# A change to a kernel

A Trainium2 kernel in raw Bass. Each change is traced through the code before it is run; then its result is given, and at the end why.

## The inputs

From the reference program:

~~~python
D_MODEL = 1024
BATCH = 1
SEQ = 256
DEPTH = 2
GRID_W = 64
HEAD_DIM = 64
A_Q_HEADS = 8
A_KV_HEADS = 2
A_GROUP = A_Q_HEADS // A_KV_HEADS
B_HEADS = 4
B_V_DIM = 2 * HEAD_DIM
A_WIDTH = A_Q_HEADS * HEAD_DIM
B_WIDTH = B_HEADS * B_V_DIM
A_Q_COLS = A_Q_HEADS * HEAD_DIM
A_KV_COLS = A_KV_HEADS * HEAD_DIM
B_QK_COLS = 2 * B_HEADS * HEAD_DIM
B_V_COLS = B_HEADS * B_V_DIM
IN_COLS = A_Q_COLS + 2 * A_KV_COLS + 2 * B_QK_COLS + B_V_COLS
N_BRANCH = 2
D_FF = 2816
Q_BLOCK = 128
ROPE_THETA = 10000.0
ROPE_AXIS_DIM = HEAD_DIM // 2
N_ADA = 9
EPS = 1e-6
CTX_LEN = 256
MIX_HALF = D_MODEL // 2
RET_HEADS = 4
RET_DV = MIX_HALF // RET_HEADS
RET_DK = RET_DV // 2
RET_DECAY_BASE = 5
GLA_HEADS = 4
GLA_DV = MIX_HALF // GLA_HEADS
GLA_DK = GLA_DV // 2
GLA_GATE_RANK = 16
GLA_GATE_TAU = 16.0
SCAN_CHUNK = 64
RET_QK = RET_HEADS * RET_DK
RET_V = RET_HEADS * RET_DV
GLA_QK = GLA_HEADS * GLA_DK
GLA_V = GLA_HEADS * GLA_DV
ATT_HEAD_DIM = 64
ATT_Q_HEADS = D_MODEL // ATT_HEAD_DIM
def setup_inputs(seed=0):
    out = dict(first_inputs(seed))
    for name, value in second_inputs(seed + 1).items():
        if name != "x":
            out[name + "_2"] = value
    return out
def setup_inputs(seed=0):
    import zlib
    import numpy as np
    out = dict(_drawn_inputs(seed))
    spreads = {}
    factors = {'ada_b': 4.479,
     'norm_g': 7.278,
     'qk_g': 8.0,
     'lam_p': 8.0,
     'subln_g': 8.0,
     'b_gate': 24.742,
     'final_g': 2.777,
     'ev_gla_gk_b_2': 8.0,
     'ev_gla_norm_g_2': 91.068,
     'od_sink_2': 34.157,
     'ev_ret_theta_2': 6.468}
    for name, (base, spread) in spreads.items():
        noise = np.random.default_rng([zlib.crc32(name.encode()), seed]).standard_normal(out[name].shape)
        drawn = base * np.exp(spread * noise) if base else spread * noise
        out[name] = __import__('jax').numpy.asarray(drawn.astype(out[name].dtype))
    for name, factor in factors.items():
        out[name] = (out[name] * factor).astype(out[name].dtype)
    return out
~~~

## The kernel

This version passes the check below. Parts that the changes do not touch are left out, as marked.

~~~python
from contextlib import ExitStack
import numpy as np
import concourse.bass as bass
from concourse import mybir
F32 = mybir.dt.float32
F32R = mybir.dt.float32r
ALU = mybir.AluOpType
ACT = mybir.ActivationFunctionType
AX_X = mybir.AxisListType.X
P = 128
T = 256
D = 1024
KB = D // P
CH = 2048
RING = 3
# ... lines 16 to 20 left out
SCALE = 0.125
# ... lines 22 to 26 left out
    ones = np.ones((P, P))
# ... lines 28 to 69 left out
        self.sem, self.name, self.book, self.count = sem, name, book, 0
    def next(self, key):
        self.count += 1
        self.book[self.name, key] = self.count
        return 1
# ... lines 75 to 78 left out
    def at(self, key):
        if self.book["known"]:
            return self.book[self.name, key]
        return 1
def program(nc, A, out_ap, book):
    ctx = ExitStack()
    with ctx:
# ... lines 86 to 94 left out
        xhi = sb("xhi", [P, KB, T], F32R)
# ... lines 96 to 98 left out
        hid = sb("hid", [P, 3, 2, T])
        resx = sb("resx", [P, KB, T])
        resc = sb("resc", [P, KB, T])
        nraw = sb("nraw", [P, KB, T])
# ... lines 103 to 110 left out
        R = ctx.enter_context(nc.psum_tensor("R", [P, 4, 512], F32))
        Y = ctx.enter_context(nc.psum_tensor("Y", [P, 4, 512], F32))
# ... lines 113 to 115 left out
        ident, ones = K("ident"), K("ones")
        eps6, eps5, one = K("cols")[:, 0:1], K("cols")[:, 1:2], K("cols")[:, 2:3]
        cos_sin = table[:, 0:2 * T].rearrange("p (a t) -> p a t", a=2)
        qk_table = table[:, 2 * T:4 * T].rearrange("p (a t) -> p a t", a=2)
        def part(at, blocks, width=T):
            return arena[:, at * 256:at * 256 + blocks * width].rearrange("p (b t) -> p b t", b=blocks)
# ... lines 122 to 156 left out
        def pc(name, k=0, n=1):
            a = row_at[name] + k
            return pcol[:, a:a + n]
# ... lines 160 to 167 left out
        def ec(name, k=0, n=None):
            a, w = ecol_at[name]
            return ecol[:, a + k:a + k + (w - k if n is None else n)]
        stat = ecol[:, 80:160]
# ... lines 172 to 175 left out
        MODS = {
            "start": ([ada(0, 0), ada(0, 1)], []),
            "F0": ([ada(0, 2)], [ada(0, v) for v in range(3, 8)]),
            "in0": ([ada(0, 8), ada(1, 0)], []),
            "F1": ([ada(1, 1)], [ada(1, v) for v in range(2, 7)]),
            "F2": ([ada(1, 7)], [wmod(0, v, 1) for v in range(5)]),
# ... lines 182 to 193 left out
        def mc(key, k=0, n=1):
            a = mod_col[key] * KB + k
            return mcol[:, a:a + n]
# ... lines 197 to 203 left out
        first, n = {}, 0
# ... lines 205 to 214 left out
        hi_done, lo_done, chunk_used = sem("hi_done"), sem("lo_done"), sem("chunk_used")
# ... lines 216 to 224 left out
        lrw_landed = signal("lrw_landed")
        out_landed = sem("out_landed")
        pe_out = signal("pe_out")
        act_out = signal("act_out")
        dve_out = signal("dve_out")
# ... lines 230 to 235 left out
        words = lambda ap: ap.rearrange("p b t -> p (b t)")
        rstd = hid[:, 2, 1, :]
        EVEN = {
# ... lines 239 to 251 left out
            "ki": [words(part(18 + i, 1)) for i in range(2)],
        }
        ODD = {
            "q": part(0, 8), "k": part(8, 2, 512), "v": part(12, 2, 512), "kdup": part(16, 4, 512),
# ... lines 256 to 261 stand in the diff
            sp.wait_ge(dve_out.sem, dve_out.at("rows_clear0"))
            for g, o, k, c0, w, src in rows:
                sp.dma_start(arena[o:o + k, g * P + c0:g * P + c0 + w], src).then_inc(param_landed, 16)
# ... lines 265 to 273 left out
            def load(n, src, i=0, shape=(8, 256)):
                if n >= RING or not isinstance(i, int):
                    sp.wait_ge(lo_done, START + n - RING + 1 + 6 * i)
                dst = stage[:, n % RING, :].rearrange("p (a b) -> p a b", a=shape[0])
                sp.dma_start(dst, src).then_inc(chunk_landed[n % RING], 16)
# ... lines 279 to 321 left out
                sp.wait_ge(dve_out.sem, dve_out.at(("even_free", which)))
                e = EVEN
                key = lrw_landed
                sp.dma_start(e["lrw"], A["ev_w_in_2"][0].rearrange("(k p) n -> p k n", p=P)[:, :, 3072:3104]).then_inc(key.sem, key.dma((which, 0)))
# ... lines 326 to 371 left out
        def _(pe):
# ... lines 373 to 385 left out
            def split_wait(key, q=3):
                pe.wait_ge(x_split.sem, x_split.at((key, q)))
            def first_chunk(n, bank, key):
                pe.wait_ge(lo_done, START + n + 1)
                for k in range(8):
                    if k % 2 == 0:
                        split_wait(key, k // 2)
                    for f in range(2):
                        last = product(bank[:, f * T:f * T + T], k * 256 + f * P, k, f,
                                       (xhi[:, k, :], xlo[:, k, :]), n % RING, k == 0 and f == 0, k == 7)
                last.then_inc(chunk_used, 1)
            def up_chunk(n, bank, i=0):
                pe.wait_ge(lo_done, START + n + 1 + 6 * i)
                for f in range(2):
                    for k in range(8):
                        last = product(bank[:, f * T:f * T + T], k * 256 + f * P, k, f,
                                       (xhi[:, k, :], xlo[:, k, :]), n % RING, k == 0, k == 7)
                last.then_inc(chunk_used, 1)
# ... lines 404 to 440 left out
            def zero_y():
                for b in range(4):
                    mm(Y[:, b, :], K("cols")[:, 3:4].to_broadcast([P, P]), base[:, 0:512], start=True, stop=False,
                       skip_group_check=True)
            def mlp(name):
                n, pr = first[name], pair0[name]
                def up(j, n, i=0):
# ... lines 448 to 451 left out
                    up_chunk(n, R[:, 0, :], i)
                def down(j, n, i=0):
# ... lines 454 to 460 stand in the diff
                        up(1 + j, n + 1 + 2 * j, b)
                        if j == 0 and m is not None:
# ... lines 463 to 467 left out
            def turn_mod(phase, m, i=0, banks=None):
                banks = R[:, 2:4, :] if banks is None else banks
                pe.wait_ge(mod_step, 8 * (m + 1) + 8 * i)
                if m > 0:
                    pe.wait_ge(mod_taken, m + i)
# ... lines 473 to 495 stand in the diff
            pe.wait_ge(param_landed, nparam)
            pe.wait_ge(dve_out.sem, dve_out.at("rows_clear"))
# ... lines 498 to 501 left out
            for s, (src, res) in enumerate(((arena[:, 2048:4096], resx), (nraw[:].rearrange("p b t -> p (b t)"), resc))):
# ... lines 503 to 508 left out
                pe.wait_ge(act_out.sem, act_out.at(("turned", s)))
            small = arena[0:1, 1024:1024 + 536]
            mm(R[:, 1, 0:24], ones[0:1, :], small[:, 0:24], start=True, stop=True).then_inc(pe_out.sem, pe_out.next("small"))
            pe.wait_ge(dve_out.sem, dve_out.at("lam"))
            mm(R[:, 2, 0:2], ones[0:1, :], stat[0:1, 4:6], start=True, stop=True).then_inc(pe_out.sem, pe_out.next("lam"))
            def mixer(l):
# ... lines 515 to 613 left out
                for c in range(4):
                    branch = c // 2
                    if c == 0:
                        split_wait(("branch_a", l), 1)
                    if c == 2:
                        split_wait(("branch_b", l), 1)
                        pe.wait_ge(dve_out.sem, dve_out.at(("mixed", l, 0)))
                    if c == 3:
                        pe.wait_ge(dve_out.sem, dve_out.at(("mixed", l, 1)))
                    pe.wait_ge(lo_done, START + n + c + 1)
                    for f in range(4):
                        bank = R[:, 2 * (c % 2) + f // 2, (f % 2) * T:(f % 2) * T + T]
# ... lines 626 to 628 left out
                    last.then_inc(chunk_used, 1)
                first_chunk(n + 4, Y[:, 0, :], ("mix", l))
                for c in range(1, 4):
                    up_chunk(n + 4 + c, Y[:, c, :])
            def even(which):
                e = EVEN
# ... lines 635 to 654 stand in the diff
                                mm(Y[:, d, t * T:(t + 1) * T], E["lr"][:, d, t * P:(t + 1) * P], e["gkw"][:, d, :],
                                   start=t == 0, stop=False, skip_group_check=True)
                                last = mm(Y[:, d, t * T:(t + 1) * T], ones[0:1, :], e["gkb"][:, d, :],
                                          start=False, stop=True, skip_group_check=True)
# ... lines 659 to 661 left out
                pe.wait_ge(drained.sem, drained.at(("ev", which, 11)))
                pe.wait_ge(act_out.sem, act_out.at(("la", which)))
# ... lines 664 to 670 left out
                pe.wait_ge(act_out.sem, act_out.at(("vt", which)))
                def head_out(u):
                    return Y[:, 2 + (u // 2) % 2, :]
                def decays(u):
                    kind, blk, d = u // 4, (u // 2) % 2, u % 2
                    if kind == 1:
                        pe.wait_ge(dve_out.sem, dve_out.at(("la", which)))
# ... lines 678 to 683 left out
                def intra(u):
# ... lines 685 to 693 left out
                    for h in range(2):
                        for t in range(2):
                            last = mm(R[:, 2, (2 * h + t) * P:(2 * h + t + 1) * P],
                                      E["ki"][b][64 * h:64 * h + 64, t * P:(t + 1) * P],
                                      E["qd"][b][64 * h:64 * h + 64, t * P:(t + 1) * P], start=True, stop=True,
                                      skip_group_check=True)
# ... lines 700 to 739 left out
                def norm_sums(p):
                    pe.wait_ge(act_out.sem, act_out.at(("osq", which, p)))
# ... lines 742 to 755 left out
                n = first["evo" + which]
                first_chunk(n, Y[:, 0, :], ("evo", which))
                for c in range(1, 4):
# ... lines 759 to 771 stand in the diff
                pe.wait_ge(drained.sem, drained.at(("od", 5)))
                for kt in range(4):
                    for f in range(2):
                        src = O["v"][:, f, kt * P:(kt + 1) * P]
                        last = transpose(Y[:, kt // 2, (kt % 2) * T + f * P:(kt % 2) * T + (f + 1) * P], src)
                last.then_inc(pe_out.sem, pe_out.next("odvt"))
                for g in range(5):
                    bank = R[:, g % 2, :] if g != 4 else R[:, 0, :]
                    if g >= 2:
                        pe.wait_ge(dve_out.sem, dve_out.at(("odrope", g - 2)))
                    src = [O["q"][:, 2 * g:2 * g + 2, :]] if g < 4 else [O["k"][:, 0, 0:T], O["k"][:, 1, 0:T]]
# ... lines 783 to 788 left out
                pe.wait_ge(dve_out.sem, dve_out.at(("odrope", 4)))
                pe.wait_ge(act_out.sem, act_out.at("odvt"))
# ... lines 791 to 793 left out
                pe.wait_ge(act_out.sem, act_out.at("odkdup"))
# ... lines 795 to 829 left out
                values(15)
                n = first["odo"]
# ... lines 832 to 838 stand in the diff
            rms_stat("n1")
            mixer(0)
            rms_stat("n2")
            ffn("F1")
            rms_stat("n3")
            ffn("F2")
            rms_stat("n4")
# ... lines 846 to 860 stand in the diff
            ln_stat("lx3", resx)
            pe.wait_ge(dve_out.sem, dve_out.at("final"))
            for a in range(2):
                for k in range(KB):
# ... lines 865 to 867 left out
        def _(act):
            links = [0]
            def link(ins):
                links[0] += 1
                ins.then_inc(act_chain, 1)
                act.wait_ge(act_chain, links[0])
            f = nc.scalar.activation
            def done(ins, key):
                ins.then_inc(act_out.sem, act_out.next(key))
            def conv(n, i=0):
# ... lines 878 to 881 left out
                if n >= RING:
                    act.wait_ge(chunk_used, n - RING + 1 + 6 * i)
                nc.scalar.copy(whi[:, s, :], stage[:, s, :]).then_inc(hi_done, 1)
# ... lines 885 to 891 left out
            def hidden_hi(name, j, slot, i=0, per=2):
# ... lines 893 to 895 left out
                if j >= 1 and last > 0:
                    act.wait_ge(chunk_used, last + 6 * i)
                nc.scalar.copy(hhi[:, slot, :, :], hid[:, slot, :, :]).then_inc(hidhi_done, 1)
# ... lines 899 to 913 left out
            def mlp(name):
                n = first[name]
# ... lines 916 to 921 stand in the diff
                        conv(n + 3 + 2 * j, b)
                        gate_act(name, ACT.Relu, 1 + j, R[:, 0, :], s, n + 1 + 2 * j, b, 3)
# ... lines 924 to 933 left out
            def squares(key, src, ready):
                for h in range(4):
                    if key == "n0":
# ... lines 937 to 943 stand in the diff
            def split_hi(key, blocks=KB, at=0, src=None):
                src = nraw if src is None else src
# ... lines 946 to 966 stand in the diff
                act.wait_ge(pe_out.sem, pe_out.at(("turned", s)))
                done(nc.scalar.copy(res[:].rearrange("p b t -> p (b t)").rearrange("p (b t) -> p b t", b=4), Y[:]), ("turned", s))
            act.wait_ge(dve_out.sem, dve_out.at("lamdot"))
            done(f(stat[0:1, 0:4], stat[0:1, 0:4], ACT.Exp), "lamexp")
            act.wait_ge(dve_out.sem, dve_out.at("small"))
# ... lines 972 to 975 left out
            def mixer(l):
                n = first[f"in{l}"]
                proj = part(0, 18)
                for c in range(9):
                    conv(n + c + 2)
                    act.wait_ge(chunk_used, n + c + 1)
# ... lines 982 to 1001 left out
                def exps(s):
# ... lines 1003 to 1005 left out
                    for h in range(2):
                        f(pa[:, h, :], R[:, 2 + s % 2, h * T:(h + 1) * T], ACT.Exp, scale=SCALE,
                          bias=stat[:, o + 4 + h:o + 5 + h], accum_out=stat[:, o + 8 + h:o + 9 + h])
                    for h in range(2):
                        last = f(pd[:, h, :], pd[:, h, :], ACT.Exp, scale=SCALE,
                                 bias=stat[:, o + 6 + h:o + 7 + h], accum_out=stat[:, o + 10 + h:o + 11 + h])
# ... lines 1012 to 1028 left out
                for s in range(8):
# ... lines 1030 to 1033 left out
                    act.wait_ge(chunk_used, n + s + 1)
                    for h in range(2):
                        last = f(gates[:, 2 * s + h, :], R[:, 0, h * T:(h + 1) * T], ACT.Sigmoid,
                                 bias=pc("b_gate", 16 * l + 2 * s + h))
# ... lines 1038 to 1046 left out
                act.wait_ge(chunk_used, n + 8)
# ... lines 1048 to 1053 left out
                act.wait_ge(chunk_used, n + 4)
                split_hi(("mix", l))
                for c in range(4, 8):
# ... lines 1057 to 1073 stand in the diff
                        link(f(la, z, ACT.Abs))
                        link(f(la, la, ACT.Exp, scale=-1.0))
                        done(f(la, la, ACT.Ln, bias=one), ("la", which))
                act.wait_ge(drained.sem, drained.at(("ev", which, 11)))
# ... lines 1078 to 1081 left out
                def exps(u):
                    kind = u // 4
                    if kind == 0:
                        act.wait_ge(dve_out.sem, dve_out.at(("bcum", which, u)))
                        src, sc = E["ei"], 1.0
                    else:
                        act.wait_ge(pe_out.sem, pe_out.at(("bcum", which, u)))
                        act.wait_ge(dve_out.sem, dve_out.at(("dec", which, u - 1)))
                        src, sc = R[:, 0, 0:T], 1.0 / 16.0
                    act.wait_ge(dve_out.sem, dve_out.at(("scan", which, u - 1)) if u else dve_out.at(("bcum", which, 0)))
                    f(E["eb"], src, ACT.Exp, scale=sc)
                    done(f(E["ei"], src, ACT.Exp, scale=-sc), ("ee", which, u))
                def take_ke(u):
                    act.wait_ge(pe_out.sem, pe_out.at(("ke", which, u)))
                    nc.scalar.copy(words(E["kt"][u % 2]), R[:, 1, 0:T]).then_inc(drained.sem, drained.next(("ke", which, u)))
                def norm_out(p):
                    o = Y[:, 2 + p % 2, :]
                    act.wait_ge(pe_out.sem, pe_out.at(("o", which, 2 * p + 1)))
                    if p >= 1:
                        act.wait_ge(dve_out.sem, dve_out.at(("y", which, p - 1)))
# ... lines 1102 to 1108 left out
                        norm_out((u - 3) // 2)
                norm_out(3)
                split_hi(("evo", which))
# ... lines 1112 to 1127 stand in the diff
                    conv(n + c + 2)
                    act.wait_ge(chunk_used, n + c + 1)
                    dst = O["q"][:, 2 * c:2 * c + 2, :] if c < 4 else O["k" if c == 4 else "v"][:, :, 0:T]
# ... lines 1131 to 1136 left out
                def exps(h):
                    o = 20 * (h % 2)
                    act.wait_ge(dve_out.sem, dve_out.at(("odmax", h)))
                    for qt in range(2):
                        f(O["p"][h % 2][:, qt, :], R[:, qt, :], ACT.Exp, scale=SCALE,
                          bias=stat[:, o + 2 + qt:o + 3 + qt], accum_out=stat[:, o + 6 + qt:o + 7 + qt])
# ... lines 1143 to 1163 left out
                act.wait_ge(chunk_used, first["odx"] + 6)
# ... lines 1165 to 1175 left out
            rms("n3", 1, 0)
            ffn("F2")
            rms("n4", 1, 1)
# ... lines 1179 to 1195 stand in the diff
            mlp("M1")
            ln("lx3", resx)
            act.wait_ge(pe_out.sem, pe_out.at("final"))
            done(nc.scalar.copy(nraw[:].rearrange("p b t -> p (b t)").rearrange("p (a d) -> p a d", a=4), Y[:]), "out")
        @block.vector
        def _(dve):
            v = nc.vector
            links = [0]
            def link(ins):
                links[0] += 1
                ins.then_inc(dve_chain, 1)
                dve.wait_ge(dve_chain, links[0])
            def done(ins, key):
                ins.then_inc(dve_out.sem, dve_out.next(key))
            def own(key):
                dve.wait_ge(dve_out.sem, dve_out.at(key))
# ... lines 1212 to 1231 left out
            def mod_single(phase, q, lo, hi):
                for t in range(lo, hi):
                    mod_step_op(phase, mod_first[phase] + q, MODS[phase][0][q][3], t)
# ... lines 1235 to 1238 left out
            def take_mod(m, i=0, banks=None):
                banks = R[:, 2:4, :] if banks is None else banks
                dve.wait_ge(mod_turned, m + 1 + i)
                dst = mcol[:, 8 * m:8 * m + 8] if isinstance(i, int) else mcol[:, bass.ds(8 * i + 8 * m, 8)]
# ... lines 1243 to 1293 left out
                conv(n + 34)
            def mlp(name):
                n = first[name]
# ... lines 1297 to 1304 stand in the diff
                        conv(n + 3 + 2 * j, b)
                        gated(name, 1 + j, None, s, b, 3)
                        if name in MODS and j == 0:
# ... lines 1308 to 1329 left out
            def ff_residual(name, key, res, gain, chunks):
                for b in range(4):
                    if b < 3:
                        dve.wait_ge(pe_out.sem, pe_out.at(("y", name, b)))
# ... lines 1334 to 1343 stand in the diff
            def affine(key, src, scale, shift, dst=None):
                dst = nraw if dst is None else dst
                for k in range(KB):
# ... lines 1347 to 1349 left out
            def split_lo(key, src=None, at=0, blocks=KB):
                src = nraw if src is None else src
                for h in range(blocks // 2):
                    dve.wait_ge(act_out.sem, act_out.at((key, "xhi", h)))
                    v.tensor_tensor(xlo[:, at + 2 * h:at + 2 * h + 2, :], src[:, 2 * h:2 * h + 2, :],
                                    xhi[:, at + 2 * h:at + 2 * h + 2, :].bitcast(F32), ALU.subtract) \
                        .then_inc(x_split.sem, x_split.next((key, h)))
            def refine(y, t, sums, n, eps):
                link(v.tensor_tensor(t, y, y, ALU.mult))
# ... lines 1359 to 1376 stand in the diff
                                                      op0=ALU.mult, op1=ALU.mult)
                    done(last, (key, "n", q))
                def lo(q):
                    dve.wait_ge(act_out.sem, act_out.at((key, "xhi", q)))
                    for k in (2 * q, 2 * q + 1):
                        last = v.scalar_tensor_tensor(out=xlo[:, k, :], in0=nraw[:, k, :], scalar=mc(("ada", l, 3 * i), k),
                                                      in1=xhi[:, k, :].bitcast(F32), op0=ALU.add, op1=ALU.subtract)
                    last.then_inc(x_split.sem, x_split.next((target, q)))
                normal(0)
                for q in range(1, 4):
                    normal(q)
# ... lines 1388 to 1410 stand in the diff
            dve.wait_ge(param_landed, 16 * (len(rows) + 4))
            done(v.memset(stat[:, 79:80], 0.0), "rows_clear")
            dve.wait_ge(pe_out.sem, pe_out.at("params"))
# ... lines 1414 to 1422 left out
            dve.wait_ge(act_out.sem, act_out.at("lamexp"))
# ... lines 1424 to 1432 left out
            dve.wait_ge(act_out.sem, act_out.at("lg"))
# ... lines 1434 to 1446 left out
            def mixer(l):
# ... lines 1448 to 1459 left out
                for g, (a, w) in enumerate(((0, 2), (2, 2), (4, 1))):
                    dve.wait_ge(act_out.sem, act_out.at(("hrstd", l, g)))
                    gain = pcol[:, row_at["qk_g", l, a // 4]:row_at["qk_g", l, a // 4] + 1]
# ... lines 1463 to 1511 left out
                for c in range(4):
                    conv(n + c + 2)
                    dve.wait_ge(chunk_used, n + c + 1)
                    for b in range(2):
                        k = 4 * (c % 2) + 2 * b
                        bank = R[:, 2 * (c % 2) + b, :].rearrange("p (f t) -> p f t", f=2)
# ... lines 1518 to 1529 left out
            def rope(key, rot_key, x, rot, tmp, w, cos, sin):
# ... lines 1531 to 1534 left out
                link(v.tensor_tensor(x, x, b(cos), ALU.mult))
                done(v.tensor_tensor(x, x, tmp, ALU.add), key)
            def even(which, res):
# ... lines 1538 to 1547 stand in the diff
                            mod_single("evx", c // 5, lo, hi)
                        if c in (5, 10):
# ... lines 1550 to 1556 stand in the diff
                             ("la", which))
                dve.wait_ge(act_out.sem, act_out.at(("vt", which)))
# ... lines 1559 to 1565 left out
                def decays(u):
                    kind, blk, d, b = u // 4, (u // 2) % 2, u % 2, u % 2
                    q, k = proj[:, 12 * kind + blk, :], proj[:, 12 * kind + 2 + blk, :]
                    dve.wait_ge(act_out.sem, act_out.at(("ee", which, u)))
                    if u >= 2:
                        dve.wait_ge(pe_out.sem, pe_out.at(("o", which, u - 2)))
                    sq, sk = (1.0, SCALE) if kind == 0 else (SCALE, 1.0)
# ... lines 1573 to 1584 left out
                def scan(u):
# ... lines 1586 to 1593 left out
                    for i, c in enumerate(order):
# ... lines 1595 to 1597 left out
                        dst = sp[:, order[i + 1], :] if i < 3 else E["fin"][:, u, :]
# ... lines 1599 to 1602 left out
                def y_out(p):
                    kind, blk = p // 2, p % 2
                    dve.wait_ge(act_out.sem, act_out.at(("orstd", which, p)))
                    y = words(nraw[:, 2 * p:2 * p + 2, :])
                    gate = words(proj[:, 12 * kind + 8 + 2 * blk:12 * kind + 10 + 2 * blk, :])
                    link(v.tensor_tensor(y, Y[:, 2 + p % 2, :], E["sq"], ALU.mult))
# ... lines 1609 to 1620 left out
                for h in range(4):
                    done(v.memset(stat[:, 64 + h:65 + h], 0.0), (("evo", which), "n", h))
                split_lo(("evo", which))
                if which == "c":
# ... lines 1625 to 1642 stand in the diff
                    conv(n + c + 2)
                dve.wait_ge(table_landed.sem, table_landed.at(1))
# ... lines 1645 to 1660 left out
                def normalise(h):
                    o = 20 * (h % 2)
                    dve.wait_ge(act_out.sem, act_out.at(("odexp", h)))
# ... lines 1664 to 1684 left out
            ada_residual("F2", "n4", 1, 0)
            rms("n4", ("in", 1), 1, 1)
# ... lines 1687 to 1709 stand in the diff
            alpha(resx)
            mlp("M1")
            mlp_residual("M1", "lx3", resx, 1, 1)
# ... lines 1713 to 1740 left out
~~~

## The check

Each version is built for the chip and then run in the instruction-level simulator with its race detector on. The run must end, and the outputs must be finite and agree with the reference within bounds. A version can fail by a data race, a semaphore race, a deadlock, NaN or inf, wrong values, a read of memory that it has not written, or a refusal by the build. The simulator fills memory that was never written with NaN and refuses most reads of bytes that still belong to an earlier tile. The race detector takes semaphore waits and drains, with what follows from them, as order. Queue order serves between TensorE's matmuls and transposes, except in the row-tile case below; on another engine it does not order a compute instruction's write after an earlier compute instruction's read, whatever the distance. It also counts as data races, when nothing orders them, two engines on one PSUM bank and 32-partition quadrant, reads included; two matmuls from different row tiles of one tiling mode into one bank and quadrant; and two Pool instructions in which different Q7 cores both read or both write the same 16 partitions, the cores being counted from each operand's start partition. A wait on an engine's compute instruction covers its earlier compute instructions. Most reads of SBUF or PSUM bytes last written under another tensor's name are refused, padding included.

## Change 1, to the kernel above

~~~diff
--- before.py
+++ after.py
@@ -256,6 +256,15 @@
             "vtok": part(24, 4), "p": [part(28 + 4 * i, 2, 512) for i in range(2)],
             "pt": [part(36 + 4 * i, 4) for i in range(2)],
         }
+        one_block = lambda at: part(at, 1)[:, 0, :]
+        beside_even = (part(24, 8), one_block(45), one_block(46), Y[:, 2, 0:T], Y[:, 3, 0:T])
+        beside_mlp = (part(0, 8), one_block(8), one_block(9), R[:, 1, 0:T], R[:, 1, T:2 * T])
+        STATS = {"n6": beside_even, "lc0": beside_even, "lx0": beside_mlp, "lc1": beside_mlp,
+                 "lx1": (part(24, 8), one_block(32), one_block(33), Y[:, 2, 0:T], Y[:, 3, 0:T])}
+        alone = (nraw[:], rstd, hid[:, 2, 0, :], R[:, 1, 0:T], R[:, 0, 0:T])
+        stats_of = lambda key: STATS.get(key, alone)
+        MLP_LN = {"Mc": ("lx0", resx), "M0": ("lc1", resc)}
+        EVEN_LN = {"c": ("n6", resx), "x": ("lc0", resc)}
         block = ctx.enter_context(nc.Block())
         @block.sync
         def _(sp):
@@ -454,7 +463,11 @@
                     pe.wait_ge(hidden_ready, START + pr + j + 1 + 3 * i)
                     down_chunk(n, j % 3, i, False, name if j == 15 else None)
                 up(0, n)
+                if name in MLP_LN:
+                    mean_sums(*MLP_LN[name])
                 zero_y()
+                if name in MLP_LN:
+                    column_sums(MLP_LN[name][0])
                 m = mod_first[name] + len(MODS[name][0]) - 1 if name in MODS else None
                 with pe.Fori(0, BODIES) as b:
                     for j in range(3):
@@ -473,23 +486,24 @@
                 for k in range(KB):
                     last = nc.tensor.transpose(banks[:, k // 4, (k % 4) * P:(k % 4 + 1) * P], macc_of(phase)[:, k * P:(k + 1) * P], ident)
                 last.then_inc(mod_turned, 1)
-            def column_sums(key, src, matrix=ones, bank=0):
+            def column_sums(key):
+                src, _, _, _, out = stats_of(key)
                 for h in range(4):
                     pe.wait_ge(act_out.sem, act_out.at((key, "sq", h)))
                     for k in range(2 * h, 2 * h + 2):
-                        last = mm(R[:, bank, 0:T], matrix, src[:, k, :], start=k == 0, stop=k == 7)
+                        last = mm(out, ones, src[:, k, :], start=k == 0, stop=k == 7, skip_group_check=True)
                 last.then_inc(pe_out.sem, pe_out.next((key, "sum")))
             def mean_sums(key, src):
                 for k in range(8):
                     if k % 2 == 0:
                         pe.wait_ge(dve_out.sem, dve_out.at((key, "res", k // 2)))
-                    last = mm(R[:, 1, 0:T], ones, src[:, k, :], start=k == 0, stop=k == 7)
+                    last = mm(stats_of(key)[3], ones, src[:, k, :], start=k == 0, stop=k == 7, skip_group_check=True)
                 last.then_inc(pe_out.sem, pe_out.next((key, "mean")))
             def rms_stat(key):
-                column_sums(key, nraw)
+                column_sums(key)
             def ln_stat(key, res):
                 mean_sums(key, res)
-                column_sums(key, nraw)
+                column_sums(key)
             def transpose(out, src, n=P):
                 return nc.tensor.transpose(out, src, ident[0:n, 0:n])
             nparam = 16 * (len(rows) + 4)
@@ -635,20 +649,31 @@
                 proj, vtok = e["proj"], e["vtok"]
                 E = EVEN
                 n = first["ev" + which]
-                split_wait(("ev", which))
-                pe.wait_ge(lrw_landed.sem, lrw_landed.at((which, 2)))
-                for d in range(2):
-                    for k in range(8):
-                        last = mm(R[0:16, 3, d * T:(d + 1) * T], e["lrw"][:, k, 16 * d:16 * d + 16], nraw[:, k, :],
-                                  start=k == 0, stop=k == 7, skip_group_check=True)
-                last.then_inc(pe_out.sem, pe_out.next(("lr", which)))
+                other, other_res = EVEN_LN[which]
+                first_chunk(n, R[:, 0, :], ("ev", which))
+                if which == "c":
+                    column_sums(other)
+                else:
+                    mean_sums(other, other_res)
                 for c in range(12):
                     if c >= 3:
                         pe.wait_ge(drained.sem, drained.at(("ev", which, c - 3)))
-                    up_chunk(n + c, R[:, c % 3, :])
+                    if c:
+                        up_chunk(n + c, R[:, c % 3, :])
+                    if c == 1:
+                        pe.wait_ge(lrw_landed.sem, lrw_landed.at((which, 2)))
+                        for d in range(2):
+                            for k in range(8):
+                                last = mm(R[0:16, 3, d * T:(d + 1) * T], e["lrw"][:, k, 16 * d:16 * d + 16], nraw[:, k, :],
+                                          start=k == 0, stop=k == 7, skip_group_check=True)
+                        last.then_inc(pe_out.sem, pe_out.next(("lr", which)))
+                    if which == "x" and c == 3:
+                        column_sums(other)
+                    if c == 4:
+                        pe.wait_ge(dve_out.sem, dve_out.at((other, "rooted")))
                     if which == "x" and c in (5, 10):
                         turn_mod("evx", mod_first["evx"] + c // 10, banks=Y[:, 2:4, :])
-                    if c == 1:
+                    if c == 2:
                         pe.wait_ge(act_out.sem, act_out.at(("lr", which)))
                         for d in range(2):
                             for t in range(2):
@@ -759,13 +784,14 @@
                     up_chunk(n + c, Y[:, c, :])
             def odd():
                 O = ODD
-                split_wait("odc")
                 n = first["odc"]
-                for c in range(2):
-                    up_chunk(n + c, R[:, c, :])
+                first_chunk(n, R[:, 0, :], "odc")
+                mean_sums("lx1", resx)
+                up_chunk(n + 1, R[:, 1, :])
+                column_sums("lx1")
                 n = first["odx"]
-                split_wait("odx")
-                for c in range(6):
+                first_chunk(n, R[:, 2, :], "odx")
+                for c in range(1, 6):
                     if c >= 2:
                         pe.wait_ge(drained.sem, drained.at(("od", c - 2)))
                     up_chunk(n + c, R[:, 2 + c % 2, :])
@@ -832,7 +858,7 @@
                 first_chunk(n, Y[:, 0, :], "odo")
                 for c in range(1, 4):
                     up_chunk(n + c, Y[:, c, :])
-            column_sums("n0", nraw)
+            rms_stat("n0")
             for m in range(2):
                 turn_mod("start", m)
             ffn("F0")
@@ -846,15 +872,10 @@
             mixer(1)
             rms_stat("n5")
             ffn("F3")
-            rms_stat("n6")
             even("c")
-            ln_stat("lc0", resc)
             even("x")
-            ln_stat("lx0", resx)
             mlp("Mc")
-            ln_stat("lc1", resc)
             mlp("M0")
-            ln_stat("lx1", resx)
             odd()
             ln_stat("lx2", resx)
             mlp("M1")
@@ -916,6 +937,8 @@
                 conv(n + 2)
                 gate_act(name, ACT.Relu, 0, R[:, 0, :], 0, n, 0, 3)
                 hidden_hi(name, 0, 0, 0, 3)
+                if name in MLP_LN:
+                    ln(*MLP_LN[name])
                 def body(b):
                     for j in range(3):
                         s = (1 + j) % 3
@@ -937,7 +960,7 @@
                         act.wait_ge(act_out.sem, act_out.at(("turned", 1)))
                     else:
                         act.wait_ge(dve_out.sem, dve_out.at(ready(h)))
-                    done(f(nraw[:, 2 * h:2 * h + 2, :], src[:, 2 * h:2 * h + 2, :], ACT.Square), (key, "sq", h))
+                    done(f(stats_of(key)[0][:, 2 * h:2 * h + 2, :], src[:, 2 * h:2 * h + 2, :], ACT.Square), (key, "sq", h))
             def inv_root(out, src, n, eps):
                 link(f(out, src, ACT.Ln, scale=1.0 / n, bias=eps))
                 return f(out, out, ACT.Exp, scale=-0.5)
@@ -946,21 +969,22 @@
                 for h in range(blocks // 2):
                     act.wait_ge(dve_out.sem, dve_out.at((key, "n", h)))
                     done(nc.scalar.copy(xhi[:, at + 2 * h:at + 2 * h + 2, :], src[:, 2 * h:2 * h + 2, :]), (key, "xhi", h))
+            def root(key, eps):
+                act.wait_ge(pe_out.sem, pe_out.at((key, "sum")))
+                _, dst, _, _, sums = stats_of(key)
+                done(inv_root(dst, sums, D, eps), (key, "rstd"))
             def rms(key, l=0, i=0):
                 squares(key, resx, lambda h: (key, "res", h))
-                act.wait_ge(pe_out.sem, pe_out.at((key, "sum")))
-                done(inv_root(rstd, R[:, 0, 0:T], D, eps6), (key, "rstd"))
-                if key != "n6":
-                    for k in range(KB):
-                        if k % 2 == 0:
-                            act.wait_ge(dve_out.sem, dve_out.at((key, "n", k // 2)))
-                        last = f(xhi[:, k, :], nraw[:, k, :], ACT.Identity, bias=mc(("ada", l, 3 * i), k))
-                        if k % 2 == 1:
-                            done(last, (key, "xhi", k // 2))
+                root(key, eps6)
+                for k in range(KB):
+                    if k % 2 == 0:
+                        act.wait_ge(dve_out.sem, dve_out.at((key, "n", k // 2)))
+                    last = f(xhi[:, k, :], nraw[:, k, :], ACT.Identity, bias=mc(("ada", l, 3 * i), k))
+                    if k % 2 == 1:
+                        done(last, (key, "xhi", k // 2))
             def ln(key, res):
                 squares(key, res, lambda h: (key, "centered", h))
-                act.wait_ge(pe_out.sem, pe_out.at((key, "sum")))
-                done(inv_root(rstd, R[:, 0, 0:T], D, eps5), (key, "rstd"))
+                root(key, eps5)
             act.wait_ge(dve_out.sem, dve_out.at("pcol"))
             done(f(cact[:].rearrange("p a k -> p (a k)"), pcol[:, 0:24], ACT.Silu), "cact")
             for s, res in enumerate((resx, resc)):
@@ -1057,17 +1081,24 @@
                     conv(n + c + 2)
             def even(which):
                 E = EVEN
-                split_hi(("ev", which))
                 n = first["ev" + which]
                 proj = E["proj"]
-                act.wait_ge(pe_out.sem, pe_out.at(("lr", which)))
-                done(nc.scalar.copy(words(E["lr"]), R[0:16, 3, :]), ("lr", which))
+                other, other_res = EVEN_LN[which]
                 for c in range(12):
                     conv(n + c + 2)
                     act.wait_ge(chunk_used, n + c + 1)
                     nc.scalar.copy(words(proj[:, 2 * c:2 * c + 2, :]), R[:, c % 3, :]) \
                         .then_inc(drained.sem, drained.next(("ev", which, c)))
-                    if c == 2:
+                    if c == 0:
+                        squares(other, other_res, lambda h: (other, "res" if which == "c" else "centered", h))
+                    if c == 1:
+                        act.wait_ge(pe_out.sem, pe_out.at(("lr", which)))
+                        done(nc.scalar.copy(words(E["lr"]), R[0:16, 3, :]), ("lr", which))
+                        if which == "c":
+                            root(other, eps6)
+                    if c == 3 and which == "x":
+                        root(other, eps5)
+                    if c == 3:
                         act.wait_ge(pe_out.sem, pe_out.at(("z", which)))
                         la = E["la"].rearrange("p d t f -> p d (t f)")
                         z = Y[:, 0:2, :]
@@ -1112,16 +1143,20 @@
                 n = first["evo" + which]
                 for c in range(4):
                     conv(n + c + 2)
+                act.wait_ge(chunk_used, n + 4)
+                split_hi(("ev", "x") if which == "c" else "Mc")
             def odd():
                 O = ODD
-                split_hi("odc")
                 n = first["odc"]
                 for c in range(2):
                     conv(n + c + 2)
                     act.wait_ge(chunk_used, n + c + 1)
                     dst = O["k" if c == 0 else "v"][:, :, T:2 * T]
                     last = nc.scalar.copy(dst, R[:, c, :].rearrange("p (f t) -> p f t", f=2))
+                    if c == 0:
+                        squares("lx1", resx, lambda h: ("lx1", "centered", h))
                 last.then_inc(drained.sem, drained.next("odc"))
+                root("lx1", eps5)
                 split_hi("odx")
                 n = first["odx"]
                 for c in range(6):
@@ -1179,17 +1214,16 @@
             mixer(1)
             rms("n5", 1, 2)
             ffn("F3")
-            rms("n6")
+            act.wait_ge(chunk_used, first["F3"] + 31)
+            split_hi(("ev", "c"))
             even("c")
-            ln("lc0", resc)
             even("x")
-            ln("lx0", resx)
-            split_hi("Mc")
             mlp("Mc")
-            ln("lc1", resc)
+            act.wait_ge(chunk_used, first["Mc"] + 30)
             split_hi("M0")
             mlp("M0")
-            ln("lx1", resx)
+            act.wait_ge(chunk_used, first["M0"] + 30)
+            split_hi("odc")
             odd()
             ln("lx2", resx)
             split_hi("M1")
@@ -1297,8 +1331,14 @@
                 conv(n + 2)
                 gated(name, 0, None, 0, 0, 3)
                 hidden_lo(name, 0, 0, 0, 3)
+                if name in MLP_LN:
+                    ln_center(*MLP_LN[name])
                 if name in MODS:
-                    mod_single(name, 0, 0, 8)
+                    mod_single(name, 0, 0, 4)
+                if name in MLP_LN:
+                    ln_finish(*MLP_LN[name], 0, 0 if name == "Mc" else 1)
+                if name in MODS:
+                    mod_single(name, 0, 4, 8)
                 def body(b):
                     for j in range(3):
                         s = (1 + j) % 3
@@ -1334,10 +1374,12 @@
                     else:
                         dve.wait_ge(chunk_used, first[name] + chunks)
                     residual_bank(key, res, gain, b)
-            def out_residual(key, n, res, gain):
+            def out_residual(key, n, res, gain, next_split=None):
                 for b in range(4):
                     conv(n + b + 2)
                     dve.wait_ge(chunk_used, n + b + 1)
+                    if b == 3 and next_split is not None:
+                        split_lo(next_split)
                     residual_bank(key, res, gain, b)
             def wide(ap, blocks=KB):
                 return ap.unsqueeze(1).to_broadcast([P, blocks, T])
@@ -1359,18 +1401,21 @@
                 link(v.scalar_tensor_tensor(out=t, in0=sums, scalar=n * eps, in1=t, op0=ALU.add, op1=ALU.mult))
                 link(v.tensor_scalar(t, t, -0.5 / n, 1.5, ALU.mult, ALU.add))
                 link(v.tensor_tensor(y, y, t, ALU.mult))
+            def take_root(key, eps):
+                dve.wait_ge(act_out.sem, act_out.at((key, "rstd")))
+                _, y, room, _, sums = stats_of(key)
+                refine(y, room, sums, D, eps)
+                done(v.memset(stat[:, 60:61], 0.0), (key, "rooted"))
+            def final_norm(key):
+                take_root(key, 1e-6)
+                for k in range(KB):
+                    last = v.scalar_tensor_tensor(out=resx[:, k, :], in0=resx[:, k, :], scalar=pc("final_g", k), in1=stats_of(key)[1],
+                                                  op0=ALU.mult, op1=ALU.mult)
+                link(last)
             def rms(key, target, l, i):
-                if key != "n6":
-                    link(v.scalar_tensor_tensor(out=ec("scale"), in0=mc(("ada", l, 3 * i + 1), 0, 8), scalar=1.0,
-                                                in1=pc("norm_g", 24 * l + 8 * i, 8), op0=ALU.add, op1=ALU.mult))
-                dve.wait_ge(act_out.sem, act_out.at((key, "rstd")))
-                refine(rstd, hid[:, 2, 0, :], R[:, 0, 0:T], D, 1e-6)
-                if key == "n6":
-                    for k in range(KB):
-                        last = v.scalar_tensor_tensor(out=resx[:, k, :], in0=resx[:, k, :], scalar=pc("final_g", k), in1=rstd,
-                                                      op0=ALU.mult, op1=ALU.mult)
-                    link(last)
-                    return
+                link(v.scalar_tensor_tensor(out=ec("scale"), in0=mc(("ada", l, 3 * i + 1), 0, 8), scalar=1.0,
+                                            in1=pc("norm_g", 24 * l + 8 * i, 8), op0=ALU.add, op1=ALU.mult))
+                take_root(key, 1e-6)
                 def normal(q):
                     for k in (2 * q, 2 * q + 1):
                         last = v.scalar_tensor_tensor(out=nraw[:, k, :], in0=resx[:, k, :], scalar=ec("scale", k, 1), in1=rstd,
@@ -1388,23 +1433,27 @@
                     lo(q - 1)
                 lo(3)
             def ln(key, res, layer, i):
+                ln_center(key, res)
+                ln_finish(key, res, layer, i)
+            def ln_center(key, res):
                 dve.wait_ge(pe_out.sem, pe_out.at((key, "mean")))
                 own((key, "res", 3))
                 for h in range(4):
                     x = res[:, 2 * h:2 * h + 2, :]
-                    done(v.scalar_tensor_tensor(out=x, in0=wide(R[:, 1, 0:T], 2), scalar=-1.0 / D, in1=x,
+                    done(v.scalar_tensor_tensor(out=x, in0=wide(stats_of(key)[3], 2), scalar=-1.0 / D, in1=x,
                                                 op0=ALU.mult, op1=ALU.add), (key, "centered", h))
-                dve.wait_ge(act_out.sem, act_out.at((key, "rstd")))
-                refine(rstd, hid[:, 2, 0, :], R[:, 0, 0:T], D, 1e-5)
-                link(v.tensor_tensor(res[:], res[:], wide(rstd), ALU.mult))
+            def ln_finish(key, res, layer, i):
+                take_root(key, 1e-5)
+                link(v.tensor_tensor(res[:], res[:], wide(stats_of(key)[1]), ALU.mult))
                 g, b = 16 * layer + 8 * i, 16 * layer + 8 * i
                 for k in range(KB):
                     last = v.tensor_scalar(res[:, k, :], res[:, k, :], pc("ln_g", g + k), pc("ln_b", b + k), ALU.mult, ALU.add)
                 link(last)
-            def modulated(key, res, which, layer, vec):
+            def modulated(key, res, which, layer, vec, split=True):
                 link(v.tensor_scalar(ec("scale"), mc(("mod", layer, vec + 1, which), 0, 8), 1.0, None, ALU.add))
                 affine(key, res, lambda k: ec("scale", k, 1), lambda k: mc(("mod", layer, vec, which), k))
-                split_lo(key)
+                if split:
+                    split_lo(key)
             for i, count in enumerate((lo_done, gated_done, hidden_ready, act_done)):
                 v.memset(stat[:, 72 + i:73 + i], 0.0).then_inc(count, START)
             done(v.memset(arena[:, (groups - 1) * P:groups * P], 0.0), "rows_clear0")
@@ -1538,10 +1587,16 @@
                 E = EVEN
                 proj = E["proj"]
                 ci = 1 if which == "x" else 2
-                modulated(("ev", which), res, ci, 0, 0)
+                other, other_res = EVEN_LN[which]
                 n = first["ev" + which]
                 for c in range(12):
                     conv(n + c + 2)
+                    if which == "c" and c == 1:
+                        final_norm(other)
+                    if which == "x" and c == 0:
+                        ln_center(other, other_res)
+                    if which == "x" and c == 3:
+                        ln_finish(other, other_res, 0, 0)
                     if which == "x":
                         if c < 10:
                             lo, hi = (0, 2, 4, 6, 7, 8)[c % 5], (0, 2, 4, 6, 7, 8)[c % 5 + 1]
@@ -1550,7 +1605,7 @@
                             take_mod(mod_first["evx"] + c // 10, banks=Y[:, 2:4, :])
                         if c == 10:
                             mod_bias("evx")
-                    if c == 3:
+                    if c == 4:
                         dve.wait_ge(act_out.sem, act_out.at(("la", which)))
                         la = E["la"].rearrange("p d t f -> p d (t f)")
                         done(v.scalar_tensor_tensor(out=la, in0=Y[:, 0:2, :], scalar=0.0, in1=la, op0=ALU.min, op1=ALU.subtract),
@@ -1625,18 +1680,24 @@
                     done(v.memset(stat[:, 66:67], 0.0), ("even_free", "x"))
                 n = first["evo" + which]
                 alpha(res)
-                out_residual("l" + which + "0", n, res, lambda k: mc(("mod", 0, 2, ci), k))
+                if which == "c":
+                    modulated(("ev", "x"), resx, 1, 0, 0, split=False)
+                else:
+                    modulated("Mc", resc, 2, 0, 3, split=False)
+                    alpha(resc)
+                out_residual("l" + which + "0", n, res, lambda k: mc(("mod", 0, 2, ci), k), ("ev", "x") if which == "c" else "Mc")
             def alpha(res):
                 link(v.tensor_scalar(res[:], res[:], ALPHA, None, ALU.mult))
             def mlp_residual(name, key, res, layer, ci):
                 ff_residual(name, key, res, lambda k: mc(("mod", layer, 5, ci), k), 32)
             def odd():
                 O = ODD
-                modulated("odc", resc, 2, 1, 0)
                 n = first["odc"]
                 conv(n + 2)
+                ln_center("lx1", resx)
                 conv(n + 3)
                 dve.wait_ge(chunk_used, n + 2)
+                ln_finish("lx1", resx, 0, 1)
                 modulated("odx", resx, 1, 1, 0)
                 n = first["odx"]
                 for c in range(6):
@@ -1687,23 +1748,18 @@
             mixer(1)
             rms("n5", "F3", 1, 2)
             ffn("F3")
+            done(v.memset(stat[:, 67:68], 0.0), ("even_free", "c"))
+            modulated(("ev", "c"), resc, 2, 0, 0)
             ada_residual("F3", "n6", 1, 2)
-            done(v.memset(stat[:, 67:68], 0.0), ("even_free", "c"))
-            rms("n6", None, 0, 0)
             even("c", resc)
-            ln("lc0", resc, 0, 0)
             even("x", resx)
-            ln("lx0", resx, 0, 0)
-            modulated("Mc", resc, 2, 0, 3)
-            alpha(resc)
             mlp("Mc")
-            mlp_residual("Mc", "lc1", resc, 0, 2)
-            ln("lc1", resc, 0, 1)
             modulated("M0", resx, 1, 0, 3)
             alpha(resx)
+            mlp_residual("Mc", "lc1", resc, 0, 2)
             mlp("M0")
+            modulated("odc", resc, 2, 1, 0)
             mlp_residual("M0", "lx1", resx, 0, 1)
-            ln("lx1", resx, 0, 1)
             odd()
             ln("lx2", resx, 1, 0)
             modulated("M1", resx, 1, 1, 3)
~~~

### Trace

1. Diff hunks in order.
 - STATS table: per-key square buffer, root block, scratch block, mean bank and sum bank. n6, lc0 use part(24,8), blocks 45 and 46, Y bank 2 (mean) and Y bank 3 (sum). lx0, lc1 use part(0,8), blocks 8 and 9, R bank 1. lx1 uses part(24,8), blocks 32 and 33, Y banks 2 and 3. Other keys keep nraw, rstd, R banks 1 and 0.
 - PE mlp: mean_sums and column_sums around zero_y.
 - PE sums: destinations from the table.
 - PE even: first_chunk into R bank 0, then n6's column sums or lc0's means; lr after c=1; wait on "rooted" at c=4; z at c=2.
 - PE odd: first_chunk, lx1 means and sums in Y.
 - PE main: separate stat calls removed.
 - ACT: ln inside mlp, squares to the table's buffer, root split out, la moved to c=3, the next split_hi placed earlier behind chunk_used waits.
 - DVE: ln split into center and finish, take_root with "rooted", split_lo inside out_residual before bank 3, final_norm inside even("c"), modulated for the next stream placed before the residual.

2. PE and mlp("Mc"). Does the lx0 mean collide with Y or R? even("x") leaves Y banks 0 to 3 to out_residual. mean_sums("lx0") waits `(key, "res", k // 2)` for 0 to 3 and writes R bank 1; up(0) wrote R bank 0. `zero_y()` overwrites Y only after the fourth wait, and residual 3 is the last reader of Y. Column sums go to R[:, 1, T:2*T] after squares, which follow "centered". DVE reads the mean half while centering blocks 1 to 3, and the sum half shares its bank: column_sums can begin after sq 0, hence after centered 0. That is a question in itself: DVE centered h=1..3 reads R[:, 1, 0:T] while PE writes R[:, 1, T:2*T], the same bank and all quadrants. In the table beside_mlp puts mean and sum in one bank.

3. Following that question. DVE `ln_center` issues four ops, each reading `wide(stats_of(key)[3], 2)`, which is R[:, 1, 0:T], and signals centered h after each. ACT `squares` waits centered 0, squares blocks 0 and 1, signals sq 0. PE `column_sums` waits sq 0 only, then issues `mm(out, ones, src[:, 0, :], start=True)` into R[:, 1, T:2*T]. Between them PE has zero_y, which waits on nothing from DVE. Nothing makes this matmul wait for centered 1, 2 or 3. Columns 0..255 and 256..511 of one 2 KiB bank are the two halves. The Trainium skill's PSUM page says a TensorE write and a VectorE read of one bank and quadrant collide even at disjoint columns. Before the change the means sat in R bank 1 and the sums in R bank 0, so this pair did not share a bank. This is an unordered pair in Mc and again in M0 (lc1, same tuple).

4. Y in even("c"). The F3 output is in Y banks 0 to 3, and DVE issues `modulated(("ev", "c"), ...)` and only then `ada_residual("F3", "n6", 1, 2)`. x_split for ("ev","c") therefore precedes the residual, so first_chunk does not order it. PE then runs column_sums("n6"), whose first matmul waits sq 0; ACT's squares wait ("n6","res",0). The output is Y[:, 3, 0:T]. The printed ff_residual loops `for b in range(4)` with `residual_bank(key, res, gain, b)`. If ada_residual does the same, bank 3 is still to be read when res 0 fires. The bodies of ada_residual and residual_bank are left out, so the per-bank signal is inferred from the four res keys.

5. even("x"). mean_sums("lc0") writes Y bank 2. Here out_residual calls `split_lo(next_split)` at b=3, after residual_bank(0..2) and before residual_bank(3). first_chunk waits x_split q=3, which covers the DVE instructions before it, bank 2's read included. Y bank 3 is first written by column_sums at c=3, after "centered", and ln_center opens with `own((key, "res", 3))`. Mean and sum lie in different banks. This place is ordered. At c=5 turn_mod uses Y[:, 2:4, :], and PE waits "rooted" at c=4, signalled by the memset after refine; refine is linked, so its PSUM read is complete.

6. odd(). mlp M0 leaves Y full; DVE does `modulated("odc")`, then `mlp_residual("M0", "lx1", ...)`. PE first_chunk waits the odc split, which precedes the residual, and mean_sums("lx1") then writes Y[:, 2, 0:T] after ("lx1","res",0). The DVE read of bank 2 comes at b=2. With per-bank res signals this is the same shape as step 4, and it would also overwrite the F-block 4 result.

7. Liveness. Could an added wait close a cycle? ACT in mlp: ln waits centered, DVE ln_center waits mean, PE mean follows up(0), which needs conv n already done; column_sums needs sq, root needs the sum, ln_finish needs rstd. DVE has issued conv(n+2) and hidden_lo before it. In even("x") DVE at c=3 waits rstd; ACT root at c=3 waits the sum, issued by PE after up_chunk c=3, which needs conv(n+3), issued by DVE at c=1. No cycle appears.

8. split_hi waits. For ("ev","c") ACT waits chunk_used first["F3"]+31, and for M0 first["Mc"]+30, before writing xhi; the last up chunk in mlp order is first+29 or so (up j=15 is n+1+2*14=29), so the count 30 covers it. The arena maps of EVEN are left out, so whether part(24,8) overlaps live lr or gk data is not decidable here.

9. Weighing. Steps 4 and 6 rest on an unprinted signal placement, though its key names point one way. Step 3 stands on printed lines alone: mean and sum share R bank 1, and PE's first sum matmul is ordered only behind centered 0 while DVE still reads the bank. Values there could stay correct, so the failure would be the detector's, and step 4 would be met earlier still in the run. Both are unordered accesses to PSUM. A data race is the forecast.

Verdict before the run: it fails with a data race (chance of passing: 7 in 100).

### Result

The version failed with a data race.

~~~text
PsumBankConflict: PSUM bank conflict (core 0): PE WRITE(Y) and the earlier DVE READ(Y) both use PSUM bank 7, partitions 0-31, and nothing orders them: the earlier instruction is DVE instruction #998 and engine PE is only synchronized with DVE instructions through #992.
Prior Instruction I-14476 : DVE TensorScalarPtr out=[dt.float32@resx_set+1792:[[2048, 128], [1, 256]]] in=[dt.float32@Y_set+1792:[[2048, 128], [1, 256]], dt.float32@ecol_set+7:[[160, 128], [1, 1]], dt.float32@resx_set+1792:[[2048, 128], [1, 256]]] op0=AluOpType.mult reverse0=False op1=AluOpType.add reverse1=False apply_transpose=False is_tensor_scalar_addr=False is_scalar_tensor_tensor=True is_tensor_tensor_scan=False negate_second_output=False  update:S[dve_out]++1
Current Instruction I-6204 :  PE Matmult wait:S[act_out]>=116 out=[dt.float32@Y_set+1536:[[2048, 128], [1, 256]]] in=[dt.float32@arena_set+6144:[[12032, 128], [1, 256]], dt.float32@base_set+128:[[1672, 128], [1, 128]]] start_tensor_calc=True stop_tensor_calc=False tile_size=(128, 128) tile_position=(0, 0) 
~~~

## Trying a fix

Step 4 found it: `column_sums("n6")` writes bank 3 (`Y_set+1536`) with DVE known through #992, while #998 (`Y_set+1792`) still reads it. PE must wait for residual 3 there, for residual reads before `lx1` means (step 6), and for centering in R bank 1 (step 3).

~~~diff
--- before.py
+++ after.py
@@ -489,4 +489,6 @@
             def column_sums(key):
                 src, _, _, _, out = stats_of(key)
+                if key in STATS:
+                    pe.wait_ge(dve_out.sem, dve_out.at((key, "res" if key == "n6" else "centered", 3)))
                 for h in range(4):
                     pe.wait_ge(act_out.sem, act_out.at((key, "sq", h)))
@@ -495,4 +497,6 @@
                 last.then_inc(pe_out.sem, pe_out.next((key, "sum")))
             def mean_sums(key, src):
+                if key in STATS:
+                    pe.wait_ge(dve_out.sem, dve_out.at((key, "res", 3)))
                 for k in range(8):
                     if k % 2 == 0:
~~~

The n6 sums now follow all residual reads, the lx1 means follow the read of Y bank 2, and the lx0 and lc1 sums follow all four centering reads of R bank 1. Each added wait repeats one that the same group reaches later, directly or through the squares, so no cycle is added. The remaining risk is a second fault in left-out parts, chiefly an arena overlap of the new square buffers with EVEN tiles or modulation accumulators. Chance of passing: 70 in 100.

The patched version failed with a data race.

~~~text
RaceCondition: Single-core race (core 0)
WRITE(resc) without proper synchronization with prior op READ(resc) which is DVE instruction #1296, but this WRITE is only synchronized with DVE instructions through #1295.
Prior Instruction I-15050 : DVE TensorScalarPtr wait:S[dve_chain]>=251 out=[dt.float32@nraw_set:[[2048, 128], [1, 256]]] in=[dt.float32@resc_set:[[2048, 128], [1, 256]], dt.float32@ecol_set+8:[[160, 128], [1, 1]], dt.float32@mcol_set+224:[[304, 128], [1, 1]]] op0=AluOpType.mult reverse0=False op1=AluOpType.add reverse1=False apply_transpose=False is_tensor_scalar_addr=False is_scalar_tensor_tensor=False is_tensor_tensor_scan=False negate_second_output=False 
[cut]
~~~

### A second try, on top of the first

The first fault is gone, and another that it hid now shows; the message is cut after its prior operation. DVE #1296 is the `Mc` modulation's first op: it reads `resc_set` at block 0 and writes `nraw_set`. The linked scale op before it is #1295, the last one known. In `even("x")`, `modulated("Mc", resc, 2, 0, 3, split=False)` is followed by `alpha(resc)`, which rewrites all of `resc`. The change's `split=False` removed `split_lo`, whose waits on ACT's xhi copies had covered these reads; `M0` keeps them. The `("ev", "x")` call reads `resx`, while the code after it updates `resc`, so it needs nothing. A repair can put a wait on the last modulation op before `alpha(resc)`. `split_hi` already waits on that signal as `(key, "n", h)`.

~~~diff
--- before.py
+++ after.py
@@ -1689,4 +1689,5 @@
                 else:
                     modulated("Mc", resc, 2, 0, 3, split=False)
+                    own(("Mc", "n", 3))
                     alpha(resc)
                 out_residual("l" + which + "0", n, res, lambda k: mc(("mod", 0, 2, ci), k), ("ev", "x") if which == "c" else "Mc")
~~~

The signal for block pair 3 belongs to the end of the modulation, and a wait on it covers DVE's earlier reads of `resc`, so `alpha` may write. DVE waits only on its own issued work, so no cycle can arise. The run has now passed `even("c")`, which lowers the risk of an overlap there. The mlp and odd placements of the early sums remain untried, with arena maps left out. Chance of passing: 75 in 100.

The patched version passed the check.

The check passed; the patched version was not run on a chip. The collision and the reuse of `resc` are ordered, but the first try orders more than needed: `if key in STATS:` in `mean_sums` also holds `lx0` and `lc1`, whose means go to R bank 1, and `lc0`, ordered already. That gives up their overlap with the residual. The wait for `centered` 3 is likewise more than the sums of `lc0` and `lx1` need, because their means lie in another bank. The waits for `lx1` and `centered` were not tested alone. That signal 3 ends the modulation rests on left-out lines of `affine`.

## Why change 1 failed

Two TensorE and VectorE accesses to one PSUM bank and quadrant need an order, even at different columns: the check says so, and so does the Trainium skill's PSUM page. Before the change n6's sums went to R bank 0, away from the residual's Y banks. On a chip such a collision corrupts reads, and n6's sum would also overwrite residual block 6 if PE ran ahead.

The second fault falls under the check's rule that VectorE queue order does not order a write after an earlier read. Before the change `modulated("Mc", resc, 2, 0, 3)` ended in `split_lo`, which stood between the reads of `resc` and `alpha(resc)`.

The trace in hindsight. The forecast was right. Step 4 reached the reported pair, and inferred the per-block signal because the bodies of `ada_residual` and `residual_bank` are left out; the first message supports it. Step 3 found a second unordered pair, lx0 and lc1 with mean and sum in R bank 1, and step 6 a third, lx1's mean in Y bank 2. No run reported either, and the patched version orders both. Step 5's ordering for lc0 holds in the code, since `split_lo(next_split)` follows bank 2's residual. The overlap that step 8 left open cannot be read from the printed lines, but the patched version keeps `part(24, 8)` and passes. No step looked at what `split=False` takes away on VectorE, where `alpha(resc)` follows the modulation that reads `resc`; the first try missed it too, and its run showed it.

To carry over. When a statistic's PSUM output is moved into a bank that VectorE has still to read, for a residual or for centering, check that the first matmul waits for that bank's last VectorE read, not for the first block's signal that feeds its operand. When a change drops a helper, check which waits inside it ordered a later write on the same engine.
